# A change to a kernel

A Trainium2 kernel in Tile. Each change is traced through the code before it is run; then its result is given, and at the end why.

## The inputs

From the reference program:

~~~python
D_MODEL = 1024
BATCH = 1
SEQ = 1024
DEPTH = 1
CHUNK = 64
Q_BLOCK = 128
SB_HEAD_DIM = 64
SB_HEADS = D_MODEL // 128
SB_WIDTH = SB_HEADS * SB_HEAD_DIM
SSM_WIDTH = D_MODEL // 2
SSM_GROUP = 16
SSM_GROUPS = SSM_WIDTH // SSM_GROUP
SSM_STATE = 64
N_MEM = 256
XA_HEADS = 4
XA_HEAD_DIM = D_MODEL // XA_HEADS
D_FF = 11 * D_MODEL // 4
CONV_WIDTH = 3
RMS_EPS = 1e-6
IN_WIDTH = 3 * SB_WIDTH + SSM_WIDTH + 2 * D_MODEL
kernel_name = "hybrid_stickbreak_s5_memxattn_convffn"
_drawn_inputs = setup_inputs
def setup_inputs(seed: int = 0) -> dict:
    key = jax.random.key(seed)
    ks = jax.random.split(key, 32)
    L, D, G, P, C = DEPTH, D_MODEL, SSM_GROUPS, SSM_STATE, SSM_GROUP
    gain = lambda k: 1.0 + _normal(k, (L, D), 0.05)
    return {
        "x": _normal(ks[0], (BATCH, SEQ, D), 1.0),
        "mem": _normal(ks[1], (BATCH, N_MEM, D), 1.0),
        "norm_mix_pre": gain(ks[2]),
        "norm_mix_post": gain(ks[3]),
        "w_in": _normal(ks[4], (L, D, IN_WIDTH), D ** -0.5),
        "b_gate": _normal(ks[5], (L, 2 * D), 0.01),
        "ssm_a_re": -0.5 + _normal(ks[6], (L, G, P), 0.01),
        "ssm_a_im": jnp.pi * jnp.arange(P, dtype=jnp.float32)[None, None, :] + _normal(ks[7], (L, G, P), 0.01),
        "ssm_log_dt": jax.random.uniform(ks[8], (L, G), jnp.float32, math.log(1e-3), math.log(1e-1)),
        "ssm_b_re": _normal(ks[9], (L, G, P, C), (2 * C) ** -0.5),
        "ssm_b_im": _normal(ks[10], (L, G, P, C), (2 * C) ** -0.5),
        "ssm_c_re": _normal(ks[11], (L, G, C, P), (2 * P) ** -0.5),
        "ssm_c_im": _normal(ks[12], (L, G, C, P), (2 * P) ** -0.5),
        "ssm_d": _normal(ks[13], (L, SSM_WIDTH), 1.0),
        "ssm_w_glu": _normal(ks[14], (L, SSM_WIDTH, SSM_WIDTH), SSM_WIDTH ** -0.5),
        "ssm_b_glu": _normal(ks[15], (L, SSM_WIDTH), 0.01),
        "w_branch_attn": _normal(ks[16], (L, SB_WIDTH, D), SB_WIDTH ** -0.5),
        "w_branch_ssm": _normal(ks[17], (L, SSM_WIDTH, D), SSM_WIDTH ** -0.5),
        "w_out": _normal(ks[18], (L, D, D), D ** -0.5),
        "norm_xa_pre": gain(ks[19]),
        "norm_xa_post": gain(ks[20]),
        "norm_mem": gain(ks[21]),
        "xa_wq": _normal(ks[22], (L, D, D), D ** -0.5),
        "xa_wk": _normal(ks[23], (L, D, D), D ** -0.5),
        "xa_wv": _normal(ks[24], (L, D, D), D ** -0.5),
        "xa_wo": _normal(ks[25], (L, D, D), D ** -0.5),
        "norm_ffn_pre": gain(ks[26]),
        "norm_ffn_post": gain(ks[27]),
        "ffn_w_up": _normal(ks[28], (L, D, 2 * D_FF), D ** -0.5),
        "ffn_conv_w": _normal(ks[29], (L, CONV_WIDTH, 2 * D_FF), CONV_WIDTH ** -0.5),
        "ffn_conv_b": _normal(ks[30], (L, 2 * D_FF), 0.01),
        "ffn_w_down": _normal(ks[31], (L, D_FF, D), D_FF ** -0.5),
    }
def setup_inputs(seed=0):
    import zlib
    import numpy as np
    out = dict(_drawn_inputs(seed))
    spreads = {}
    factors = {'b_gate': 8.0,
     'ssm_a_re': 64.0,
     'ssm_b_re': 3.708,
     'ssm_b_im': 3.676,
     'ssm_c_re': 3.647,
     'ssm_c_im': 3.682,
     'ssm_b_glu': 33.472,
     'ffn_conv_b': 7.978}
    for name, (base, spread) in spreads.items():
        noise = np.random.default_rng([zlib.crc32(name.encode()), seed]).standard_normal(out[name].shape)
        drawn = base * np.exp(spread * noise) if base else spread * noise
        out[name] = __import__('jax').numpy.asarray(drawn.astype(out[name].dtype))
    for name, factor in factors.items():
        out[name] = (out[name] * factor).astype(out[name].dtype)
    return out
~~~

## The kernel

This version passes the check below. Parts that the changes do not touch are left out, as marked.

~~~python
# ... lines 1 to 3 stand in the diff
import concourse.tile as tile
from concourse import mybir
from concourse.masks import make_identity
from concourse._compat import with_exitstack
F32 = mybir.dt.float32
F32R = mybir.dt.float32r
BF16 = mybir.dt.bfloat16
AF = mybir.ActivationFunctionType
ALU = mybir.AluOpType
AX = mybir.AxisListType
PSUM = bass.MemoryType.PSUM
DRAM = bass.MemoryType.DRAM
P = 128
S = 1024
D = 1024
KT = D // P
NF = 22
EPS = 1e-6
NEG = -1e30
WS = 2
LEAD = 5
AHEAD = 8
EARLY_SSM = (10, 12, 14)
EARLY_ATT = ((15, 1), (3, 5), (7, 13), (2, 4, 6))
TWO_PI = 2.0 * math.pi
PI_CLAMP = 3.1415925
MAGIC = 12582912.0
CW1 = 6.28125
CW2 = 0.0019350051879882812
CW3 = TWO_PI - CW1 - CW2
def bc(ap, axis, shape):
    return ap.unsqueeze(axis).to_broadcast(shape)
@with_exitstack
def kernel_body(ctx: ExitStack, tc: tile.TileContext, a: dict, out: bass.AP, dbg=None):
    nc = tc.nc
    V, G, C, T = nc.vector, nc.gpsimd, nc.scalar, nc.tensor
    dma = nc.sync.dma_start
    const = ctx.enter_context(tc.tile_pool(name="const", bufs=1, side="left"))
    wpool = ctx.enter_context(tc.tile_pool(name="wpool", bufs=6, side="left"))
    dpool = ctx.enter_context(tc.tile_pool(name="dpool", bufs=1, space=DRAM))
    ha = ctx.enter_context(tc.tile_pool(name="ha", bufs=4, side="left"))
# ... lines 45 to 50 stand in the diff
    x1_d = dpool.tile([KT, P, D], F32, name="x1_d")
    x2_d = dpool.tile([KT, P, D], F32, name="x2_d")
    sd = [dpool.tile([7, P, 512], F32, name=f"sd{q}") for q in range(NF // 2)]
    td = [dpool.tile([4, P, 512], F32, name=f"td{q}") for q in range(NF // 2)]
    ident = const.tile([P, P], F32, name="ident")
    make_identity(nc, ident)
    identb = const.tile([P, P], BF16, name="identb")
    V.tensor_copy(identb, ident)
    maskb = const.tile([P, P], BF16, name="maskb")
    G.memset(maskb, 0.0)
    G.affine_select(
        out=maskb, in_=maskb, compare_op=ALU.is_gt, fill=NEG, base=0,
        pattern=[[-1, P]], channel_multiplier=1,
    )
    zcol = const.tile([P, 1], F32, name="zcol")
    G.memset(zcol, 0.0)
    mhalf = const.tile([P, 1], F32, name="mhalf")
    G.memset(mhalf, -0.5)
    bgate = const.tile([P, 16], F32, name="bgate")
    bglu = const.tile([P, 4], F32, name="bglu")
    psum = {}
    @contextmanager
    def banks(**tags):
        outer = dict(psum)
        with tc.tile_pool(name="ps_" + "_".join(tags), bufs=1, space=PSUM, reuse_waits="tile") as pool:
            psum.clear()
            psum.update({t: (pool, w, n) for t, (w, n) in tags.items()})
            yield
        psum.clear()
        psum.update(outer)
    def ps(tag):
        pool, w, n = psum[tag]
        return pool.tile([P, w], F32, tag=tag, name="ps_" + tag, bufs=n)
    def four(tag):
        if psum[tag][1] == 512:
            return [ps(tag) for _ in range(4)]
        t = [ps(tag), ps(tag)]
        return [t[0][:, :512], t[0][:, 512:], t[1][:, :512], t[1][:, 512:]]
    class Halves:
        def __init__(self, tag):
            self.tag, self.rest = tag, []
        def __call__(self):
            if not self.rest:
                t = ps(self.tag)
                self.rest = [t[:, 512:], t[:, :512]]
            return self.rest.pop()
    def f(ap):
        return ap.bitcast(F32)
    def wload(src, n=1024, lo=None):
        ws = wpool.tile([P, 1024], F32, tag="ws", name="ws", bufs=WS)
        wl = wpool.tile([P, 1024], F32R, tag="w", name="wl")
        wh = wpool.tile([P, 1024], F32R, tag="w", name="wh")
        dma(ws[:, :n], src)
        C.copy(wh[:, :n], ws[:, :n])
        if lo == "dma":
            C.mul(wl[:, :n], ws[:, :n], -1.0)
            G.dma_start(wl[:, :n], src, accum_op=ALU.add)
            return wh, wl
        (lo or V).tensor_tensor(wl[:, :n], ws[:, :n], f(wh[:, :n]), op=ALU.subtract)
        return wh, wl
    def mm3(acc, sh, sl, mh, ml, first, last):
        T.matmul(acc, sh, mh, start=first, stop=False)
        T.matmul(acc, sh, ml, start=False, stop=False)
        T.matmul(acc, sl, mh, start=False, stop=last)
    def split(dh, dl, src, lo=None):
        C.copy(dh, src)
        (lo or V).tensor_tensor(dl, src, f(dh), op=ALU.subtract)
    def projT_steps(acc, w, nk, hsl):
        wh, wl = w
        for k in range(nk):
            mh, ml = hsl(k)
            mm3(acc, wh[:, k * P:(k + 1) * P], wl[:, k * P:(k + 1) * P], mh, ml, k == 0, k == nk - 1)
            yield
    def projT(acc, w, nk, hsl):
        drain(projT_steps(acc, w, nk, hsl))
    def projN_steps(acc, chunks, stat, lo=None, order=None, have=None):
        have = {} if have is None else have
        order = order or range(len(chunks))
        for c in order:
            if c not in have:
                have[c] = wload(chunks[c], lo=lo)
            wh, wl = have[c]
            for k2 in range(2):
                k = 2 * c + k2
                for i in range(len(acc)):
                    sh, sl = stat(i, k)
                    mm3(acc[i], sh, sl, wh[:, k2 * 512:(k2 + 1) * 512], wl[:, k2 * 512:(k2 + 1) * 512],
                        c == order[0] and k2 == 0, c == order[-1] and k2 == 1)
                    yield
    def projN(acc, chunks, stat, lo=None):
        for _ in projN_steps(acc, chunks, stat, lo):
            pass
        return acc
    class Fill:
        def __init__(self, steps, count, slots):
            self.steps, self.rate, self.due = steps, count / slots, 0.0
        def __call__(self, slots=1):
            self.due += self.rate * slots
            while self.due >= 1.0:
                self.due -= 1.0
                next(self.steps, None)
    def pump(steps, n=1):
        for _ in range(n):
            next(steps, None)
    def drain(steps):
        for _ in steps:
            pass
# ... lines 158 to 165 left out
        G.tensor_tensor(o, r, mhalf, op=ALU.pow)
# ... lines 167 to 169 left out
        C.activation(xn, xt, AF.Square, accum_out=ss[:, 0:1])
        r = rstd_of(pool, ss)
        V.scalar_tensor_tensor(xn, xt, r, gain, op0=ALU.mult, op1=ALU.mult)
# ... lines 173 to 186 left out
    def h_hi(k, sl):
        return hT[0][k // 4][:, k % 4, sl]
    def h_lo(k, sl):
        return hT[1][k // 4][:, k % 4, sl]
    ra = ExitStack()
    ra.enter_context(banks(m=(512, 4), f=(512, 4)))
    pa = ra.enter_context(tc.tile_pool(name="pa", bufs=1, side="right"))
    r0 = ExitStack()
    p0 = r0.enter_context(tc.tile_pool(name="p0", bufs=1, side="right", reuse_waits="tile"))
# ... lines 196 to 204 left out
    def v_quad(qd, lo=None):
        acc = four("f")
# ... lines 207 to 213 left out
    drain(v_quad(0))
    def gate_early(gi, pool, tag, bufs, lo=G):
        w = wload(a["w_in_T"][8 + gi], lo=lo)
        for h in range(2):
            sl = slice(h * 512, (h + 1) * 512)
            acc = ps("f")
            yield from projT_steps(acc, w, KT, lambda k, sl=sl: (h_hi(k, sl), h_lo(k, sl)))
            gt = pool.tile([P, 512], F32, tag=tag, name="glog", bufs=bufs)
            C.activation(gt, acc, AF.Identity, bias=bgate[:, gi:gi + 1])
            dma(g_d[gi][:, sl], gt)
    U = [pa.tile([P, 8, 8, 16], F32, tag="uy", name=f"U{i}", bufs=4) for i in range(4)]
    def u_half(uh):
        acc = projN(four("mf"[uh]), [a["w_in_N"][1, c] for c in range(4)],
                    lambda i, k: (h_hi(k, slice(4 * uh + i, S, 8)), h_lo(k, slice(4 * uh + i, S, 8))))
# ... lines 228 to 233 left out
    pq = rp.enter_context(tc.tile_pool(name="pq", bufs=1, side="right", reuse_waits="tile"))
# ... lines 235 to 250 left out
    G.tensor_tensor(dt, ec, ldt, op=ALU.pow)
    V.tensor_tensor(xr, a_re, dt, op=ALU.mult)
    V.tensor_scalar(xr8, xr, 8.0, None, op0=ALU.mult)
    G.tensor_tensor(mag, ec, xr, op=ALU.pow)
    G.tensor_tensor(rho, ec, xr8, op=ALU.pow)
# ... lines 256 to 261 left out
    V.tensor_scalar(nq, nq, MAGIC, None, op0=ALU.add)
# ... lines 263 to 292 left out
    V.tensor_tensor(den, a_re, a_re, op=ALU.mult)
    V.tensor_tensor(t32, a_im, a_im, op=ALU.mult)
    V.tensor_tensor(den, den, t32, op=ALU.add)
    V.reciprocal(inv, den)
    V.tensor_tensor(cr, nr, a_re, op=ALU.mult)
    V.tensor_tensor(t32, ni, a_im, op=ALU.mult)
    V.tensor_tensor(cr, cr, t32, op=ALU.add)
    V.tensor_tensor(cr, cr, inv, op=ALU.mult)
    V.tensor_tensor(ci, ni, a_re, op=ALU.mult)
    V.tensor_tensor(t32, nr, a_im, op=ALU.mult)
    V.tensor_tensor(ci, ci, t32, op=ALU.subtract)
    V.tensor_tensor(ci, ci, inv, op=ALU.mult)
# ... lines 305 to 313 left out
    V.tensor_scalar(tx2, b2, sg, None, op0=ALU.mult)
    V.tensor_tensor(X, b1, crb, op=ALU.mult)
    V.tensor_tensor(tx, tx2, cib, op=ALU.mult)
    V.tensor_tensor(X, X, tx, op=ALU.add)
    V.tensor_tensor(Xs, tx2, crb, op=ALU.mult)
    V.tensor_tensor(tx, b1, cib, op=ALU.mult)
    V.tensor_tensor(Xs, Xs, tx, op=ALU.subtract)
# ... lines 321 to 374 left out
    def ssm_front(o, q, fill):
# ... lines 376 to 385 left out
        C.copy(E1, ev)
        C.copy(E2[:, :, 0, :], ev[:, :, 1, :])
# ... lines 388 to 394 left out
        V.tensor_tensor(F1, prb, y1b, op=ALU.mult)
        G.tensor_tensor(tq1, pib, y2b, op=ALU.mult)
        V.tensor_tensor(F1, F1, tq1, op=ALU.add)
        V.tensor_tensor(F2, prb, y2b, op=ALU.mult)
        G.tensor_tensor(tq2, pib, y1b, op=ALU.mult)
        G.tensor_tensor(F2, F2, tq2, op=ALU.subtract)
        fill(2)
        u_ps = ps("m")
        for j in range(4):
            T.transpose(u_ps[:, j * P:(j + 1) * P], U[o][:, 4 * q + j].rearrange("p m c -> p (m c)"), ident)
        Ug = pb.tile([P, 4, P], F32, tag="Ug", name="Ug", bufs=2)
        C.copy(Ug, u_ps.rearrange("p (g j) -> p g j", g=4))
        fill(2)
        b_ps, bs_ps = ps("m"), ps("m")
        for j in range(4):
            T.matmul(b_ps[:, j * P:(j + 1) * P], E1[:, j].rearrange("p h n -> p (h n)"), Ug[:, j],
                     start=True, stop=True)
            T.matmul(bs_ps[:, j * P:(j + 1) * P], E2[:, j].rearrange("p h n -> p (h n)"), Ug[:, j],
# ... lines 413 to 419 left out
        G.tensor_tensor(bp, bp, bt, op=ALU.add)
        r = pb.tile(s3, F32, tag="r", name="r")
        for j in range(4):
            V.tensor_tensor_scan(r[:, j], rho[:, g0 + 4 * q + j:g0 + 4 * q + j + 1].to_broadcast([P, P]),
                                 bp[:, j], 0.0, op0=ALU.mult, op1=ALU.add)
        rc = pb.tile(s3, F32, tag="rc", name="rc", bufs=2)
        rsn = pb.tile(s3, F32, tag="rsn", name="rsn", bufs=2)
        G.memset(rc[:, :, 0:1], 0.0)
        G.memset(rsn[:, :, 0:1], 0.0)
        V.tensor_tensor(rc[:, :, 1:P], r[:, :, 0:P - 1], cq[:, :, 0:P - 1], op=ALU.mult)
        G.tensor_tensor(rsn[:, :, 1:P], r[:, :, 0:P - 1], sq[:, :, 0:P - 1], op=ALU.mult)
        return Ug, rc, rsn, F1, F2
    def ssm_back(o, q, fill, Ug, rc, rsn, F1, F2):
        Tt, y8 = octets[o][3:]
        y_ps = ps("m")
        for j in range(4):
            yo = y_ps[:, j * P:(j + 1) * P]
            T.matmul(yo, Ug[:, j], Tt[:, :, 4 * q + j, :], start=True, stop=False)
            T.matmul(yo, rc[:, j], F1[:, j].rearrange("p m c -> p (m c)"), start=False, stop=False)
            T.matmul(yo, rsn[:, j], F2[:, j].rearrange("p m c -> p (m c)"), start=False, stop=True)
            fill()
        C.activation(y8[:, :, 4 * q:4 * q + 4, :].rearrange("p t g c -> p g t c"),
                     y_ps.rearrange("p (g t c) -> p g t c", g=4, t=8), AF.Gelu_apprx_tanh)
        if q == 0:
            return
        yT.append(pa.tile([P, S], F32, tag="uy", name=f"yT{o}", bufs=4))
        yv = yT[o].rearrange("p (j t) -> p t j", t=8)
        for h in range(2):
            yt_ps = ps("m")
            for t in range(4):
                T.transpose(yt_ps[:, t * P:(t + 1) * P], y8[:, 4 * h + t].rearrange("p g c -> p (g c)"), ident)
            C.copy(yv[:, 4 * h:4 * h + 4, :], yt_ps.rearrange("p (t j) -> p t j", t=4))
    def ssm_fill():
        yield from v_quad(1, lo=V)
        for gi in EARLY_SSM:
            yield from gate_early(gi, pa, "vt", 1, lo=V)
    steps = ssm_fill()
    fill = Fill(steps, 32 + 16 * len(EARLY_SSM), 66)
    pend = []
    for n in range(8):
        if n % 2 == 0:
            ssm_setup(n // 2)
        pend.append((n // 2, n % 2, fill, *ssm_front(n // 2, n % 2, fill)))
        if len(pend) == 2:
            ssm_back(*pend.pop(0))
    ssm_back(*pend.pop(0))
    drain(steps)
    rs.close()
    rg = ExitStack()
    pg = rg.enter_context(tc.tile_pool(name="pg", bufs=1, side="right", reuse_waits="tile"))
    yh = [pg.tile([P, S], F32R, name=f"yh{i}") for i in range(4)]
    yl = [pg.tile([P, S], F32R, name=f"yl{i}") for i in range(4)]
    for i in range(4):
        split(yh[i], yl[i], yT[i])
    for m in range(4):
        w = wload(a["w_glu_T"][m], 512)
        og = pg.tile([P, S], F32, tag="og", name="og", bufs=2)
        for h in range(2):
            sl = slice(h * 512, (h + 1) * 512)
            acc = ps("f")
            projT(acc, w, 4, lambda k: (yh[k][:, sl], yl[k][:, sl]))
            C.activation(og[:, sl], acc, AF.Sigmoid, bias=bglu[:, m:m + 1])
            G.tensor_tensor(og[:, sl], og[:, sl], yT[m][:, sl], op=ALU.mult)
        dma(os_d[m], og)
# ... lines 484 to 609 stand in the diff
    pm = rm.enter_context(tc.tile_pool(name="pm", bufs=1, side="right", reuse_waits="tile"))
    mg = [pm.tile([P, S], F32, name=f"mg{i}") for i in range(KT)]
    rc_ = ExitStack()
    pc = rc_.enter_context(tc.tile_pool(name="pc", bufs=2, side="right", reuse_waits="tile"))
    gates, branch = {}, {}
    early = EARLY_SSM + sum(EARLY_ATT, ())
    def gate(br, d):
        gi = (8 if br == 0 else 0) + d
        if gi in early:
            gates[br, d] = gt = pc.tile([P, S], F32, tag="gt", name="gt", bufs=3)
            dma(gt, g_d[gi])
            C.activation(gt, gt, AF.Sigmoid)
            return
        w = wload(a["w_in_T"][8 + gi])
        gates[br, d] = gt = pc.tile([P, S], F32, tag="gt", name="gt", bufs=3)
        for h in range(2):
            sl = slice(h * 512, (h + 1) * 512)
            acc = ps("f")
            projT(acc, w, KT, lambda k: (h_hi(k, sl), h_lo(k, sl)))
            C.activation(gt[:, sl], acc, AF.Sigmoid, bias=bgate[:, gi:gi + 1])
    def branch_in(br):
        oh, ol = [], []
# ... lines 632 to 637 stand in the diff
            oh.append(th)
            ol.append(tl)
        branch[br] = oh, ol
    def merge(br, d):
        oh, ol = branch[br]
        w = wload(a[("w_bs_T", "w_ba_T")[br]][d], 512)
        gt = gates[br, d]
        for h in range(2):
            sl = slice(h * 512, (h + 1) * 512)
            acc = ps("f")
            projT(acc, w, 4, lambda k: (oh[k][:, sl], ol[k][:, sl]))
            if br == 0:
                V.tensor_tensor(mg[d][:, sl], acc, gt[:, sl], op=ALU.mult)
            else:
                V.tensor_tensor(gt[:, sl], acc, gt[:, sl], op=ALU.mult)
                G.tensor_tensor(mg[d][:, sl], mg[d][:, sl], gt[:, sl], op=ALU.add)
    memT = pc.tile([P, 2, KT, 256], F32R, name="memT", bufs=1)
    def mem_norm():
        gme = gain_row(pc, "g_mem")
        for t in range(2):
            xt = pc.tile([P, D], F32, tag="o32", name="xm")
            dma(xt, a["mem"][t * P:(t + 1) * P, :])
            xn = pc.tile([P, D], F32, tag="o32", name="xmn")
            norm_T(pc, "t", xt, xn, gme,
                   lambda kk: (memT[:, 0, 4 * kk:4 * kk + 4, t * P:(t + 1) * P],
                               memT[:, 1, 4 * kk:4 * kk + 4, t * P:(t + 1) * P]))
    def mem_k(m):
        w = wload(a["xa_wk_T"][m])
        acc = ps("t")[:, :256]
        projT(acc, w, KT, lambda k: (memT[:, 0, k, :], memT[:, 1, k, :]))
        kt32 = pc.tile([P, 512], F32, tag="kv", name="kt32")
        C.copy(kt32[:, :256], acc)
        dma(mk_d[:, m, :], kt32[:, :256])
    def mem_v(dh):
        acc = [ps("t"), ps("t")]
        for _ in projN_steps(acc, [a["xa_wv_N"][dh, c] for c in range(4)],
                             lambda i, k: (memT[:, 0, k, i * P:(i + 1) * P], memT[:, 1, k, i * P:(i + 1) * P])):
            yield
        for i in range(2):
            v32 = pc.tile([P, 512], F32, tag="kv", name="mv32")
            C.copy(v32, acc[i])
            dma(mv_d[:, i, dh * 512:(dh + 1) * 512], v32)
    gate(0, 0)
    branch_in(0)
    mem_norm()
    gate(0, 1)
    for br in range(2):
        for d in range(KT):
            if d + 2 < KT:
                gate(br, d + 2)
            elif br == 0:
                gate(1, d + 2 - KT)
            merge(br, d)
            if br == 0:
                mem_k(d)
            else:
                if d % 4 == 0:
                    vs = mem_v(d // 4)
                pump(vs, 4 if d % 4 < 3 else 99)
        if br == 0:
            branch_in(1)
    rc_.close()
    hb = ctx.enter_context(tc.tile_pool(name="hb", bufs=4, side="left", reuse_waits="tile"))
    mT = []
    for h in range(2):
        mh = hb.tile([P, KT, 512], F32R, tag="hb", name=f"mh{h}")
        ml = hb.tile([P, KT, 512], F32R, tag="hb", name=f"ml{h}")
        for d in range(KT):
            split(mh[:, d], ml[:, d], mg[d][:, h * 512:(h + 1) * 512])
        mT.append((mh, ml))
    rm.close()
    rps = ExitStack()
    rps.enter_context(banks(m=(512, 6), t=(512, 2)))
    class OutProj:
        def __init__(self, pool, h, oT_, wname, xres, gpost, gpre, xout, put):
            self.__dict__.update(locals())
            self.xn = {}
            self.ys = [pool.tile([P, D], F32, tag="y", name="y", bufs=4) for _ in range(4)]
            self.ss = [pool.tile([P, 2], F32, tag="ss2", name="ss2", bufs=8) for _ in range(4)]
        def steps(self, dh, acc, tiles=range(4), lo=G, order=None, have=None):
            tiles = list(tiles)
            yield from projN_steps(acc, [a[self.wname][dh, c] for c in range(4)],
                                   lambda i, k: (self.oT_[0][:, k, tiles[i] * P:(tiles[i] + 1) * P],
                                                 self.oT_[1][:, k, tiles[i] * P:(tiles[i] + 1) * P]),
                                   lo=lo, order=order, have=have)
            for n, i in enumerate(tiles):
# ... lines 724 to 726 left out
        def mm(self, dh, acc, tiles=range(4), lo=G):
            drain(self.steps(dh, acc, tiles, lo))
# ... lines 729 to 750 left out
    p5 = r5.enter_context(tc.tile_pool(name="p5", bufs=1, side="right", reuse_waits="tile"))
# ... lines 752 to 754 left out
    def mix_out(h):
        def put(i, kk, tp):
            split(*(d[:, 4 * kk:4 * kk + 4, i * P:(i + 1) * P] for d in h2[h]), tp)
# ... lines 758 to 767 left out
        for dst, src in ((mk, mk_d), (mv, mv_d)):
# ... lines 769 to 778 left out
    for _ in range(7):
        pump(fin)
        pump(st, 3)
    drain(st)
    drain(fin)
    st = m1.steps(1, four("m"))
    for _ in range(4):
        pump(st, 6)
        pump(ml)
    drain(st)
# ... lines 789 to 799 left out
    for _ in range(6):
        pump(fin)
        pump(st, 4)
    drain(fin)
    drain(st)
    r5.close()
    rps.close()
    rps.enter_context(banks(m=(512, 4), a=(512, 3), t=(512, 1)))
    r6 = ExitStack()
    p6 = r6.enter_context(tc.tile_pool(name="p6", bufs=1, side="right", reuse_waits="tile"))
# ... lines 810 to 812 left out
    p6a = r6a.enter_context(tc.tile_pool(name="p6a", bufs=1, side="right", reuse_waits="tile"))
    have, yu, su, lows, again = {}, {}, {}, {}, [0]
    def wo_chunk(x):
# ... lines 816 to 823 left out
        ws = wpool.tile([P, 1024], F32, tag="ws", name="ws", bufs=WS)
        wl = wpool.tile([P, 1024], F32R, tag="w", name="wl")
        wh = wpool.tile([P, 1024], F32R, tag="w", name="wh")
# ... lines 827 to 830 left out
    def unit(u, tag, plan):
        yu[u] = [p6.tile([P, D], F32, tag="y", name="y", bufs=4) for _ in range(2)]
        su[u] = [p6.tile([P, 2], F32, tag="ss2", name="ss2", bufs=8) for _ in range(2)]
        seq = [(dh, c) for dh, *chunks in plan for c in chunks]
        for n, (dh, c) in enumerate(seq):
# ... lines 836 to 842 left out
            wh, wl = have[dh, c]
# ... lines 844 to 856 left out
        dh, acc = out_of[u]
        ysl = yu[u][i][:, dh * 512:(dh + 1) * 512]
        C.activation(ysl, acc[i], AF.Square, accum_out=su[u][i][:, dh:dh + 1])
# ... lines 860 to 867 left out
        V.scalar_tensor_tensor(y, y, r, xr, op0=ALU.mult, op1=ALU.add)
# ... lines 869 to 871 left out
        C.activation(xr, y, AF.Square, accum_out=ss[:, 0:1])
        yield
        r = rstd_of(p6, ss)
        V.scalar_tensor_tensor(xr, y, r, gfp, op0=ALU.mult, op1=ALU.mult)
# ... lines 876 to 888 left out
        V.reduce_max(mx, sc, axis=AX.X)
# ... lines 890 to 895 left out
        V.tensor_tensor(pt, pt, bc(sm, 2, s3), op=ALU.mult)
# ... lines 897 to 917 left out
    pend = []
    steps = iter(())
    for n, (h, hd, tp) in enumerate((h, hd, tp) for h in range(2) for hd in range(4) for tp in range(2)):
        if n % 4 == 0:
            drain(steps)
            steps = xa_q(*ahead[n]) if n in ahead else unit(0, "m", ((0, 0, 1, 2, 3), (1, 0, 1, 2, 3)))
            fill = Fill(steps, 32, 16)
# ... lines 925 to 929 left out
    drain(steps)
    r6a.close()
    rps.close()
    rps.enter_context(banks(p=(512, 6), t=(512, 2)))
    p6b = r6.enter_context(tc.tile_pool(name="p6b", bufs=1, side="right", reuse_waits="tile"))
# ... lines 935 to 949 left out
    def hi(name, u, src):
        C.copy(hl(name, u)[0], src)
    def low(name, u, src):
        h_, l_ = hl(name, u)
        V.tensor_tensor(l_, src, f(h_), op=ALU.subtract)
# ... lines 955 to 967 left out
        V.tensor_tensor(t3, r11, tp0, op=ALU.subtract)
        tp1 = flip(u, i, 1)
        V.tensor_tensor(r, tp1, r, op=ALU.add)
        V.tensor_tensor(t, r, r11, op=ALU.subtract)
# ... lines 972 to 977 left out
        V.tensor_tensor(s4, f(ah), t, op=ALU.subtract)
        low("S2", u, t)
        yield
        V.tensor_tensor(s4, s4, f(al), op=ALU.add)
# ... lines 982 to 993 left out
    by_hand.enter_context(tc.manual_schedule(engines={mybir.EngineType.PE}))
    def both(u):
        gs = [rows(u, 0), rows(u, 1)]
        for _ in range(4):
            for g in gs:
                pump(g)
    def paced(st, *work):
        for n, go in work:
            pump(st, n)
            go()
        drain(st)
    BACK, ON = (1, 1, 2, 3, 0), (0, 0, 1, 2, 3)
    paced(unit(1, "p", (BACK, ON)), (1, lambda: both(0)), (13, lambda: drain(turn(0, 0))), (4, lambda: drain(turn(0, 1))))
# ... lines 1007 to 1009 left out
    paced(unit(2, "p", (BACK, ON)), (1, lambda: both(1)), (13, lambda: drain(turn(1, 0))), (4, lambda: drain(turn(1, 1))))
    operand(ha, "ha", "S4")
    class Pair:
        def __init__(self, p):
            self.p, self.t = p, {}
            self.wv = None
        def load_g(self):
            self.wg = wpool.tile([P, 1024], F32, tag="ws", name="wg", bufs=WS)
# ... lines 1018 to 1024 left out
        def add(self, name, x, y):
# ... lines 1026 to 1047 left out
        def operand(self, prod):
# ... lines 1049 to 1059 left out
            if prod == 5:
                src = self.add("1", self.wv[:, lo_], self.wg[:, lo_])
            elif prod == 6:
                src = self.add("2", self.wv[:, hi_], self.t["1"])
            elif prod == 7:
                src = self.add("3", self.wv[:, hi_], self.wv[:, lo_])
            else:
                if self.p == 0:
                    t2 = f(ops[0, 6])
                    src = self.add("4", self.add("4a", self.wg[:, hi_], t2[:, 0]), t2[:, 1])
                else:
                    src = self.add("4", self.wg[:, hi_], self.t["2"])
# ... lines 1072 to 1089 left out
    def product(p, prod, cols=FULL):
# ... lines 1091 to 1094 left out
        acc = whole[:, cols]
        alone = prod in (1, 2, 5) or (p, prod) == (0, 4)
        for k in range(4):
            ks = slice(k * P, (k + 1) * P)
            T.matmul(acc, bm[:, 0, ks], q[:, 0, k, cols], start=alone and k == 0, stop=False,
                     skip_group_check=True)
# ... lines 1101 to 1106 left out
        src = acc.rearrange("p (c t) -> p c t", t=P)
# ... lines 1108 to 1122 left out
    drain(turn(2, 0))
    pump(st, 4)
    drain(turn(2, 1))
# ... lines 1126 to 1130 left out
    drain(pairs[0].first(1, 2))
    pump(st, 4)
    drain(pairs[0].first(5, 6))
# ... lines 1134 to 1136 left out
    drain(st)
    uu = ha.tile([P, 4, S], F32, tag="ha", name="uu")
    tail = ExitStack()
    tail.enter_context(tc.manual_schedule(engines={mybir.EngineType.Activation, mybir.EngineType.DVE}))
# ... lines 1141 to 1150 left out
    drain(last37)
# ... lines 1152 to 1154 left out
    drain(g0)
    product(0, 3, PART[0])
    drain(g1)
    product(0, 7, PART[0])
    drain(turn(3, 0))
# ... lines 1160 to 1170 left out
    drain(st)
# ... lines 1172 to 1174 left out
        V.tensor_tensor(block(0, right, b), block(0, right, b), block(1, right, b), op=ALU.add)
# ... lines 1176 to 1178 left out
    p7 = r7.enter_context(tc.tile_pool(name="p7", bufs=1, side="right", reuse_waits="tile"))
# ... lines 1180 to 1198 left out
        C.activation(c, place(p, right), AF.Identity, bias=cw[:, 3, n:n + 1], scale=cw[:, 2, n:n + 1])
# ... lines 1200 to 1207 left out
        V.tensor_tensor(g, g, conv.pop((p, 1)), op=ALU.mult)
    def keep(dst, x, y, op):
        t = p7.tile([P, 512], F32, tag="st", name="st", bufs=5)
        V.tensor_tensor(t, x, y, op=op)
        dma(dst, t)
        return t
    def down_left(q, part):
# ... lines 1215 to 1222 left out
        else:
            s2 = keep(sd[q][5], st_.pop(q), g0[:, h0], ALU.subtract)
# ... lines 1225 to 1274 left out
    def load2():
        prod, q = steps2[len(raws)]
        n = len(raws)
        raw = (p7.tile([P, 2, 512], F32, tag="wv", name="raw") if n == 2 else
               wpool.tile([P, 2, 512], F32, tag="ws" if n < 2 else "w", name="raw", bufs=WS if n < 2 else 6))
# ... lines 1280 to 1284 left out
    def ring_add():
        if len(ring) < 6:
            pool, tag = ((ha, "ha"), (hb, "hb"))[len(ring) in (2, 3, 5)]
            ring.append(pool.tile([P, 2, 2, 2, 512], F32R, tag=tag, name="dn"))
# ... lines 1289 to 1297 left out
        for _ in range(2):
            if len(raws) < min(len(steps2), i + AHEAD + 4, 10 if i < 4 else 999):
                load2()
        for _ in range(2):
# ... lines 1302 to 1321 left out
    rps.enter_context(banks(d=(512, 8)))
    bank_b = [ps("d") for _ in range(4)]
    bank_a = [ps("d") for _ in range(4)]
    for _ in range(6):
# ... lines 1326 to 1339 left out
        for sl in ((slice(0, D),) if t < KT - 1 else (h0, h1)):
# ... lines 1341 to 1353 left out
    i2, t0 = 0, None
    for prod in (2, 1, 5, 6, 3, 7):
        acc = bank_b if prod in (2, 5, 3) else bank_a
        for k in range(NF // 2):
# ... lines 1358 to 1368 left out
            elif i2 == 4:
# ... lines 1370 to 1372 left out
                p8 = r8.enter_context(tc.tile_pool(name="p8", bufs=1, side="right", reuse_waits="tile"))
# ... lines 1374 to 1390 left out
        if prod == 3:
            t0 = tail0()
    drain(t0)
# ... lines 1394 to 1421 left out
    for dst, src in (("g_mix_pre", "norm_mix_pre"), ("g_mix_post", "norm_mix_post"), ("g_xa_pre", "norm_xa_pre"),
                     ("g_xa_post", "norm_xa_post"), ("g_mem", "norm_mem"), ("g_ffn_pre", "norm_ffn_pre"),
                     ("g_ffn_post", "norm_ffn_post")):
        o[dst] = i[src]
    w = i["w_in"]
    o["w_in_T"] = _tile_T(cat([w[:, 0:1024], w[:, 2048:4096]], 1))
# ... lines 1428 to 1463 left out
~~~

## The check

Each version is built for the chip and then run in the instruction-level simulator with its race detector on. The run must end, and the outputs must be finite and agree with the reference within bounds. A version can fail by a data race, a semaphore race, a deadlock, NaN or inf, wrong values, a read of memory that it has not written, or a refusal by the build. The simulator fills memory that was never written with NaN and refuses most reads of bytes that still belong to an earlier tile. Tile gives a tile its slot at its first write; tiles of one tag take their slots in the order in which the code first writes them, while other ready work may be reordered; a deadlock over slots is found when the kernel is built. The race detector takes semaphore waits and drains, with what follows from them, as order. Queue order serves between TensorE's matmuls and transposes, except in the row-tile case below; on another engine it does not order a compute instruction's write after an earlier compute instruction's read, whatever the distance. It also counts as data races, when nothing orders them, two engines on one PSUM bank and 32-partition quadrant, reads included; two matmuls from different row tiles of one tiling mode into one bank and quadrant; and two Pool instructions in which different Q7 cores both read or both write the same 16 partitions, the cores being counted from each operand's start partition. A wait on an engine's compute instruction covers its earlier compute instructions. Most reads of SBUF or PSUM bytes last written under another tensor's name are refused, padding included.

## Change 1, to the kernel above

~~~diff
--- before.py
+++ after.py
@@ -1,3 +1,4 @@
+import heapq
 import math
 from contextlib import ExitStack, contextmanager
 import concourse.bass as bass
@@ -45,6 +46,7 @@
     v_d = dpool.tile([S, 512], F32, name="v_d")
     os_d = dpool.tile([4, P, S], F32, name="os_d")
     oa_d = dpool.tile([4, P, S], F32, name="oa_d")
+    ol_d = dpool.tile([4, P, S], F32, name="ol_d")
     g_d = dpool.tile([16, P, S], F32, name="g_d")
     mk_d = dpool.tile([P, KT, 256], F32, name="mk_d")
     mv_d = dpool.tile([P, 2, D], F32, name="mv_d")
@@ -484,126 +486,208 @@
     rg.close()
     ra.close()
     rb = ExitStack()
-    rb.enter_context(banks(z=(512, 3), w=(512, 2), o=(512, 1), f=(512, 2)))
+    rb.enter_context(banks(z=(512, 2), w=(512, 2), o=(512, 2), f=(512, 2)))
     pat = rb.enter_context(tc.tile_pool(name="pat", bufs=2, side="right", reuse_waits="tile"))
-    qk, vo, half = {}, {}, [None]
-    def qk_proj(pp):
-        Q = [pat.tile([P, S], F32R, tag=f"q{i}", name=f"q{i}") for i in range(2)]
-        K = [pat.tile([P, S], F32R, tag=f"k{i}", name=f"k{i}") for i in range(2)]
-        kl = [pat.tile([P, S], F32R, tag=f"kl{i}", name=f"kl{i}") for i in range(2)]
-        qk[pp] = Q, K, kl
-        for idx, hi, scale in ((4 + pp, K, 1.0), (pp, Q, 0.125)):
-            w = wload(a["w_in_T"][idx])
-            for h in range(2):
-                sl = slice(h * 512, (h + 1) * 512)
-                acc = ps("f")
-                yield from projT_steps(acc, w, KT, lambda k, sl=sl: (h_hi(k, sl), h_lo(k, sl)))
-                ql = None if hi is K else pat.tile([P, 512], F32R, tag="ql", name="ql", bufs=1)
+    rb.enter_context(tc.manual_schedule(engines={mybir.EngineType.PE, mybir.EngineType.Activation,
+                                                 mybir.EngineType.DVE, mybir.EngineType.Pool}))
+    LEAD_Z, LAG_W, STEP = 20.0, 5.0, 0.70
+    events = []
+    def at(t, go):
+        heapq.heappush(events, (t, len(seen), go))
+        seen.append(t)
+    seen = []
+    def all_events():
+        while events:
+            t, _, go = heapq.heappop(events)
+            go(t)
+    class Job:
+        def __init__(self, idx, start, out):
+            self.idx, self.start, self.out = idx, start, out
+        def load(self, t):
+            self.ws = wpool.tile([P, 1024], F32, tag="ws", name="ws", bufs=WS)
+            dma(self.ws, a["w_in_T"][self.idx])
+        def high(self, t):
+            self.wh = wpool.tile([P, 1024], F32R, tag="w", name="wh")
+            C.copy(self.wh, self.ws)
+        def low(self, t):
+            self.wl = wpool.tile([P, 1024], F32R, tag="w", name="wl")
+            V.tensor_tensor(self.wl, self.ws, f(self.wh), op=ALU.subtract)
+        def step(self, t, h, k):
+            sl = slice(h * 512, (h + 1) * 512)
+            if h == 0 and k == 0:
+                self.start()
+            if k == 0:
+                self.acc = ps("f")
+            mm3(self.acc, self.wh[:, k * P:(k + 1) * P], self.wl[:, k * P:(k + 1) * P], h_hi(k, sl), h_lo(k, sl),
+                k == 0, k == KT - 1)
+            if k == KT - 1:
+                self.out(t + STEP + 0.2, h, sl, self.acc)
+    qk, vo, half = {}, {}, {}
+    def qk_tiles(pp):
+        qk[pp] = [[pat.tile([P, S], F32R, tag=f"{n}{i}", name=f"{n}{i}") for i in range(2)] for n in ("q", "k", "kl")]
+    def qk_out(pp, key, scale):
+        def out(t, h, sl, acc):
+            Q, K, kl = qk[pp]
+            hi = K if key else Q
+            def parts(t):
+                ql = None if key else pat.tile([P, 512], F32R, tag="ql", name="ql", bufs=1)
                 for i in range(2):
                     ln, xl = slice(64 * i, 64 * i + 64), slice(64 - 64 * i, 128 - 64 * i)
-                    lo = kl[i][:, sl] if hi is K else ql
+                    lo = kl[i][:, sl] if key else ql
                     C.mul(hi[i][ln, sl], acc[ln], scale)
                     V.scalar_tensor_tensor(lo[ln], acc[ln], scale, f(hi[i][ln, sl]),
                                            op0=ALU.mult, op1=ALU.subtract)
-                    if hi is K:
+                    if key:
                         dma(f(hi[i][xl, sl]), f(hi[i][ln, sl]))
                         dma(f(lo[xl]), f(lo[ln]))
                     else:
                         dma(f(hi[i][xl, sl]), f(lo[ln]))
-    def att_values(pp):
-        v32 = pat.tile([P, KT, P], F32, tag="v32", name="v32", bufs=1)
-        dma(v32, v_d[:, pp * P:(pp + 1) * P].rearrange("(k p) c -> p k c", p=P))
-        vs = []
-        for hd in range(2):
-            vv = pat.tile([P, KT, P], F32R, tag="vv", name="vv")
-            m_, x_ = slice(64 * hd, 64 * hd + 64), slice(64 - 64 * hd, 128 - 64 * hd)
-            src = v32[:, :, 64 * hd:64 * hd + 64]
-            C.copy(vv[:, :, m_], src)
-            G.tensor_tensor(vv[:, :, x_], src, f(vv[:, :, m_]), op=ALU.subtract)
-            vs.append(vv)
-        vo[pp] = vs
-    def att_weights(pp, hd, c, fill):
+            at(t, parts)
+        return out
+    def gate_out(gi):
+        def out(t, h, sl, acc):
+            def put(t):
+                gt = pat.tile([P, 512], F32, tag="glog", name="glog", bufs=2)
+                C.activation(gt, acc, AF.Identity, bias=bgate[:, gi:gi + 1])
+                dma(g_d[gi][:, sl], gt)
+            at(t, put)
+        return out
+    def values(pp, hd):
+        m_, x_ = slice(64 * hd, 64 * hd + 64), slice(64 - 64 * hd, 128 - 64 * hd)
+        def load(t):
+            vo[pp, hd] = vv = pat.tile([P, KT, P], F32R, tag="vv", name="vv")
+            dma(f(vv[:, :, x_]), v_d[:, pp * P + 64 * hd:pp * P + 64 * hd + 64].rearrange("(k p) c -> p k c", p=P))
+        def high(t):
+            vv = vo[pp, hd]
+            C.copy(vv[:, :, m_], f(vv[:, :, x_]))
+        def low(t):
+            vv = vo[pp, hd]
+            V.tensor_tensor(vv[:, :, x_], f(vv[:, :, x_]), f(vv[:, :, m_]), op=ALU.subtract)
+        return load, high, low
+    rows_of = {}
+    def scores(t, n, c, j, n0, n1):
+        (pp, hd), qi = divmod(n, 2), 2 * c + j
         Q, K, kl = qk[pp]
-        ww = []
-        for qi in (2 * c, 2 * c + 1):
-            nk = (qi + 1) * P
-            qs = slice(qi * P, (qi + 1) * P)
-            s1 = pat.tile([P, S], F32, tag="s1", name="s1", bufs=4)
-            s2 = pat.tile([P, S], F32, tag="s2", name="s2", bufs=2)
-            for n0 in range(0, nk, 512):
-                n1 = min(nk, n0 + 512)
-                diag = n1 == nk
-                z = ps("z")[:, :n1 - n0]
-                T.matmul(z, Q[hd][:, qs], K[hd][:, n0:n1], start=True, stop=False, skip_group_check=True)
-                T.matmul(z, Q[hd][:, qs], kl[hd][:, n0:n1], start=False, stop=not diag, skip_group_check=True)
-                if diag:
-                    T.matmul(z[:, n1 - n0 - P:], identb, maskb, start=False, stop=True, skip_group_check=True)
-                C.activation(s2[:, n0:n1], z, AF.Sigmoid, scale=-1.0)
-                C.activation(s1[:, n0:n1], z, AF.Sigmoid)
-                fill()
-            V.tensor_tensor_scan(s2[:, :nk][:, ::-1], s2[:, :nk][:, ::-1], zcol.to_broadcast([P, nk]), 1.0,
-                                 op0=ALU.mult, op1=ALU.add)
-            G.tensor_tensor(s1[:, 0:nk - 1], s1[:, 0:nk - 1], s2[:, 1:nk], op=ALU.mult)
-            ww.append(s1)
-        return ww
-    def att_apply(pp, hd, c, ww, fill):
-        vv = vo[pp][hd]
-        lanes = slice(64 * hd, 64 * hd + 64)
-        xl = slice(64 - 64 * hd, 128 - 64 * hd)
-        o_ps = ps("o")
-        pend_w = []
-        def weigh(kp, wth, wtl):
-            for kt in (2 * kp, 2 * kp + 1):
-                q0 = P if kt == 2 * c + 1 else 0
-                for wt in (wth, wtl):
-                    T.matmul(o_ps[:, q0:256], vv[:, kt], wt[:, (kt % 2) * 256 + q0:(kt % 2) * 256 + 256],
-                             start=(kt == 0 and wt is wth), stop=(kt == 2 * c + 1 and wt is wtl),
-                             skip_group_check=True)
-        for kp in range(c + 1):
-            w_ps = ps("w")
-            for kt in (2 * kp, 2 * kp + 1):
-                for j in range(2):
-                    if kt <= 2 * c + j:
-                        T.transpose(w_ps[:, (kt % 2) * 256 + j * P:(kt % 2) * 256 + (j + 1) * P],
-                                    ww[j][:, kt * P:(kt + 1) * P], ident)
-            wth = pat.tile([P, 512], F32R, tag="wth", name="wth", bufs=3)
-            wtl = pat.tile([P, 512], F32R, tag="wtl", name="wtl", bufs=3)
-            for sl in ((slice(0, 512),) if kp < c else (slice(0, 256), slice(384, 512))):
-                split(wth[:, sl], wtl[:, sl], w_ps[:, sl])
-            fill()
-            if kp > 0:
-                weigh(kp - 1, *pend_w.pop(0))
-            pend_w.append((wth, wtl))
-        fill()
-        weigh(c, *pend_w.pop(0))
-        if c % 2 == 0:
-            half[0] = [pat.tile([P, 512], F32, tag=t, name=t, bufs=2) for t in ("oT", "ox")]
-        oT, ox = half[0]
-        cs_ = slice((c % 2) * 256, (c % 2 + 1) * 256)
-        C.copy(oT[lanes, cs_], o_ps[lanes, 0:256])
-        V.tensor_copy(ox[xl, cs_], o_ps[xl, 0:256])
-        if c % 2:
-            dma(ox[lanes, :], ox[xl, :])
-            G.tensor_tensor(oT[lanes, :], oT[lanes, :], ox[lanes, :], op=ALU.add)
-            dma(oa_d[pp][lanes, (c // 2) * 512:(c // 2 + 1) * 512], oT[lanes, :])
-    def att_fill(pp):
-        if pp < 3:
-            yield from qk_proj(pp + 1)
-        for gi in EARLY_ATT[pp]:
-            yield from gate_early(gi, pat, "glog", 2)
-    steps = qk_proj(0)
-    pend = []
+        nk = (qi + 1) * P
+        diag = n1 == nk
+        qs = slice(qi * P, (qi + 1) * P)
+        z = ps("z")[:, :n1 - n0]
+        T.matmul(z, Q[hd][:, qs], K[hd][:, n0:n1], start=True, stop=False, skip_group_check=True)
+        T.matmul(z, Q[hd][:, qs], kl[hd][:, n0:n1], start=False, stop=not diag, skip_group_check=True)
+        if diag:
+            T.matmul(z[:, n1 - n0 - P:], identb, maskb, start=False, stop=True, skip_group_check=True)
+        w = (n1 - n0) / 512.0
+        def sig(t):
+            if diag:
+                rows_of[n, c, j] = (pat.tile([P, (2 * c + 2) * P], F32, tag=f"s1{c}", name="s1", bufs=2),
+                                    pat.tile([P, S], F32, tag="s2", name="s2", bufs=3))
+            s1, s2 = rows_of[n, c, j]
+            C.activation(s2[:, n0:n1], z, AF.Sigmoid, scale=-1.0)
+            C.activation(s1[:, n0:n1], z, AF.Sigmoid)
+        def scan(t):
+            s2 = rows_of[n, c, j][1]
+            V.tensor_tensor_scan(s2[:, n0:n1][:, ::-1], s2[:, n0:n1][:, ::-1], zcol.to_broadcast([P, n1 - n0]),
+                                 1.0 if diag else s2[:, n1:n1 + 1], op0=ALU.mult, op1=ALU.add)
+        def rest(t):
+            s1, s2 = rows_of[n, c, j]
+            e = n1 - 1 if diag else n1
+            G.tensor_tensor(s1[:, n0:e], s1[:, n0:e], s2[:, n0 + 1:e + 1], op=ALU.mult)
+        t += 0.5 * w + 0.4
+        at(t, sig)
+        at(t + 0.7 * w + 0.2, scan)
+        at(t + 2.2 * w + 0.5, rest)
+    weights_of = {}
+    def transposes(t, n, c, kp):
+        w_ps = ps("w")
+        for kt in (2 * kp, 2 * kp + 1):
+            for j in range(2):
+                if kt <= 2 * c + j:
+                    T.transpose(w_ps[:, (kt % 2) * 256 + j * P:(kt % 2) * 256 + (j + 1) * P],
+                                rows_of[n, c, j][0][:, kt * P:(kt + 1) * P], ident)
+        sls = (slice(0, 512),) if kp < c else (slice(0, 256), slice(384, 512))
+        def high(t):
+            weights_of[n, c, kp] = wth, wtl = [pat.tile([P, 512], F32R, tag=x, name=x, bufs=4) for x in ("wth", "wtl")]
+            for sl in sls:
+                C.copy(wth[:, sl], w_ps[:, sl])
+        def low(t):
+            wth, wtl = weights_of[n, c, kp]
+            for sl in sls:
+                V.tensor_tensor(wtl[:, sl], w_ps[:, sl], f(wth[:, sl]), op=ALU.subtract)
+        at(t + 0.7, high)
+        at(t + 1.4, low)
+    def weigh(t, n, c, kp):
+        pp, hd = divmod(n, 2)
+        if kp == 0:
+            half[n, c] = ps("o")
+        o_ps, vv = half[n, c], vo[pp, hd]
+        for kt in (2 * kp, 2 * kp + 1):
+            q0 = P if kt == 2 * c + 1 else 0
+            for wt in weights_of[n, c, kp]:
+                T.matmul(o_ps[:, q0:256], vv[:, kt], wt[:, (kt % 2) * 256 + q0:(kt % 2) * 256 + 256],
+                         start=(kt == 0 and wt is weights_of[n, c, kp][0]),
+                         stop=(kt == 2 * c + 1 and wt is weights_of[n, c, kp][1]), skip_group_check=True)
+        if kp < c:
+            return
+        def put(t):
+            if c % 2 == 0:
+                half[n] = pat.tile([P, 512], F32, tag="oT", name="oT", bufs=2)
+            oT = half[n]
+            C.copy(oT[:, (c % 2) * 256:(c % 2 + 1) * 256], o_ps[:, :256])
+            if c % 2:
+                lanes, xl = slice(64 * hd, 64 * hd + 64), slice(64 - 64 * hd, 128 - 64 * hd)
+                cols = slice((c // 2) * 512, (c // 2 + 1) * 512)
+                dma(oa_d[pp][lanes, cols], oT[lanes])
+                dma(ol_d[pp][lanes, cols], oT[xl])
+        at(t + 0.9, put)
+    groups = []
+    nz = nt = 0
+    for n in range(8):
+        for c in range(4):
+            for j in range(2):
+                nk = (2 * c + j + 1) * P
+                for n0 in ((512, 0) if nk > 512 else (0,)):
+                    n1 = min(nk, n0 + 512)
+                    groups.append((nz * 8 / 3 - LEAD_Z, scores, (n, c, j, n0, n1), 0.5 * (n1 - n0) / 512 + 0.1))
+                    nz += 1
+            for kp in range(c + 1):
+                groups.append((nt * 3.2, transposes, (n, c, kp), 0.45))
+                groups.append((nt * 3.2 + LAG_W, weigh, (n, c, kp), 0.5))
+                nt += 1
+    groups.sort(key=lambda g: g[0])
+    jobs, fills = [], []
     for pp in range(4):
-        drain(steps)
-        steps = att_fill(pp)
-        fill = Fill(steps, 32 * (pp < 3) + 16 * len(EARLY_ATT[pp]), 52)
-        att_values(pp)
-        for n in range(8):
-            pend.append((pp, n // 4, n % 4, att_weights(pp, n // 4, n % 4, fill)))
-            if len(pend) == 2:
-                att_apply(*pend.pop(0), fill)
-    att_apply(*pend.pop(0), fill)
-    drain(steps)
+        jobs.append([Job(4 + pp, lambda pp=pp: qk_tiles(pp), qk_out(pp, True, 1.0)),
+                     Job(pp, lambda: None, qk_out(pp, False, 0.125))])
+        jobs += [[Job(8 + gi, lambda: None, gate_out(gi))] for gi in EARLY_ATT[pp - 1]] if pp else []
+    jobs += [[Job(8 + gi, lambda: None, gate_out(gi))] for gi in EARLY_ATT[3]]
+    for k, js in enumerate(jobs):
+        seq = [(j, h) for h in range(2) for j in js] if k == 0 else [(j, h) for j in js for h in range(2)]
+        fills += [(j, h, k) for j, h in seq for k in range(KT)]
+    t, nf, begun = 0.0, 0, {}
+    def fill(upto):
+        nonlocal t, nf
+        while nf < min(upto, len(fills)):
+            job, h, k = fills[nf]
+            begun.setdefault(job, t)
+            at(t, lambda t, job=job, h=h, k=k: job.step(t, h, k))
+            t += STEP
+            nf += 1
+    fill(16)
+    for g, (_, go, args, took) in enumerate(groups):
+        at(t, lambda t, go=go, args=args: go(t, *args))
+        if go is weigh and args[1] == 0:
+            begun.setdefault(args[0], t)
+        t += took
+        fill(16 + 4 * (g + 1) if g < 4 else 32 + round((len(fills) - 32) * (g - 3) / (len(groups) - 4)))
+    fill(len(fills))
+    for job, t0 in begun.items():
+        if isinstance(job, Job):
+            for dt_, go in ((-14.0, job.load), (-5.0, job.high), (-3.8, job.low)):
+                at(t0 + dt_, go)
+        else:
+            for dt_, go in zip((-12.0, -5.0, -3.8), values(*divmod(job, 2))):
+                at(t0 + dt_, go)
+    all_events()
     rb.close()
     rm = ExitStack()
     rm.enter_context(banks(f=(512, 6), t=(512, 2)))
@@ -632,6 +716,10 @@
         for i in range(4):
             o32 = pc.tile([P, S], F32, tag="o32", name="o32")
             dma(o32, (os_d, oa_d)[br][i])
+            if br:
+                ox = pc.tile([P, S], F32, tag="o32", name="ox")
+                dma(ox, ol_d[i])
+                V.tensor_tensor(o32, o32, ox, op=ALU.add)
             th = pc.tile([P, S], F32R, tag=f"oh{i}", name="oh", bufs=1)
             tl = pc.tile([P, S], F32R, tag=f"ol{i}", name="ol", bufs=1)
             split(th, tl, o32)
~~~

### Trace

1. The diff, hunk by hunk.
- Imports `heapq`.
- Adds DRAM tile `ol_d`, [4, P, S].
- Replaces the attention section. Banks become z 2, w 2, o 2, f 2, which is 8. `manual_schedule` fixes PE, Activation, DVE and Pool to code order, and code order becomes the pop order of a time heap. New tags are `s1{c}` (2 bufs), `s2` (3), `wth`/`wtl` (4), `oT` (2) and `glog` (2). `vv` is loaded straight by DMA. The scan is cut into chunks, the diagonal chunk first.
- `branch_in(1)` loads `ol_d` and adds it to `o32`.

2. PSUM total. Each tag is 512 fp32 wide, one 2 KiB bank, so 2+2+2+2 = 8 banks. The Trainium skill's PSUM page gives 8 banks per partition. It fits.

3. The chunked scan. Take qi = 5, nk = 768: the chunks are n0 = 512 (n1 = 768, `diag`) and then n0 = 0 (n1 = 512). The second takes `s2[:, n1:n1 + 1]` = s2[:, 512:513] as its initial value, which is the last output of the reversed first scan. Then `rest` uses e = 767 for the diagonal chunk (s2 513..767) and e = 512 for the lower one (s2 1..512). The columns match the old single product s1[0:nk-1] * s2[1:nk]. The scan of the lower chunk writes s2[0:512] only, so column 512 stays. The indices hold.

4. `vv`. The load writes `f(vv[:, :, x_])`, `high` copies it into `m_`, and `low` overwrites `x_` with the difference. Every column of vv is thus written before `weigh`, provided that the events pop in that order: -12, -5 and -3.8 before the head's first weigh. They do.
The output rows of `lanes` carry the high part and those of `xl` the low part. `put` sends them to `oa_d` and `ol_d`, and the last hunk adds the two. Each [lanes, cols] pair covers both heads and both column halves, so `ol_d` is fully written.

5. Slots under fixed code order: could a new tile's first write pop before the last reader of the tile whose slot it takes?
- z: `sig` pops at t + 0.5w + 0.4, and the second score after it no earlier than t + 0.5w + 0.5w' + 0.2. This falls short only for w' = 0.25. There the fills (about 0.95 a group, 0.7 each) leave at most one of the two gaps empty, so it holds.
- w: `low` is at t + 1.4. Two transposes later is at least two transposes, two weighs and some fills, about 4.
- o: `put` is 0.9 after the last weigh; the bank's next user is at least two weighs on.
- s1{c}: scores of (n+1, 0) have key 32n + 12 against transposes of (n, 0) at 32n. For c = 3 it is 32n + 33.3 against 32n + 28.8 at the latest.
- s2: the row three later begins after two whole rows; `rest` is 3.6 after its score at w = 1.
- f: eight steps (5.6) lie between two allocations, and `parts` is 0.9 after the eighth step.
No inversion shows up here.

6. Producers before consumers in the steady state. Does `transposes` of (n, 3) pop after `rest`? The last score of (n, 3) has key 32n + 9.33 and the first transposes 32n + 19.2. At least six groups lie between, about 1.1 each, so about 6.7 against 3.6. `weigh` against `low`: at n = 7, with no scores left, about 2.8 against 1.4. Both hold.

7. The first trip, where the heap starts. `t` is 0.0 and `fill(16)` queues 16 steps at 0, 0.7, ..., 10.5, leaving t = 11.2. For k = 0 the sequence is `[(j, h) for h in range(2) for j in js]`: K h0 (steps 0 to 7), Q h0 (8 to 15), K h1, Q h1. The order looks chosen so that K h0 and Q h0 come before any score.

When are Q's bytes written? In `step`, at k = 7: `self.out(t + STEP + 0.2, h, sl, self.acc)`. `qk_out` then only queues: `at(t, parts)`. The writes `C.mul(hi[i][ln, sl], acc[ln], scale)` and the DMA `dma(f(hi[i][xl, sl]), f(lo[ln]))` sit inside `parts`.
- K h0: step 7 at 4.9, so `parts` at 5.8. Early enough.
- Q h0: step 15 at 10.5, so `parts` at 10.5 + 0.7 + 0.2 = 11.4.

When is the first score? Groups sort by key. The lowest is -20: `scores`, args (0, 0, 0, 0, 128). The loop's first trip queues it with `at(t, ...)` at t = 11.2, immediately after `fill(16)`.

8. Does anything push group 0 past 11.4? `LEAD_Z` only shifts the sort key; the queued time is `t`. Rounding of sixteen additions of 0.7 is far below 0.2. `fill` after group 0 adds steps later, not earlier. `all_events` pops strictly by time, so the score at 11.2 pops before Q's `parts` at 11.4.
`scores` at once issues `T.matmul(z, Q[hd][:, qs], K[hd][:, n0:n1], ...)` with hd = 0 and qs = 0:128. `Q[0]` was made by `qk_tiles(0)` at t = 0, and no instruction before this one in code order has written a byte of it. Both halves, lanes 0..63 (`C.mul`) and 64..127 (the DMA), come only at 11.4.

9. Could later machinery reverse it? Dependencies follow the code as traced: the read comes first and the write would be ordered after it as a write after read. PE is under `manual_schedule` too. So the matmul takes its stationary operand from a tile with no first write, hence without contents or even a slot. Group 1 does not repeat it: group 0 took 0.1625 (w = 0.25, took 0.225), and the four fills that follow bring t past 11.4. To correct that figure: 0.5 * 0.25 + 0.1 = 0.225. Only group 0 is hit, which is enough.

10. Remaining places. `ws` and `w`: a job's load is 14 before its start and `low` 3.8 before, with about 16 steps a job, so two and three jobs in flight fit. `Pool` is used only by `rest` in this section, on SBUF operands, which is legal. In `branch_in`, `o32` and `ox` take the two slots of the tag, and the DVE add follows both loads.

11. Weighing. Steps 2 to 6 and 10 close. Steps 7 and 8 do not: the first score is emitted 0.2 before Q's first half is written, on every schedule. The forecast is a read of an unwritten tile. A lesser possibility is that the same fault is reported as a slot deadlock, since the slot comes only with a write that stands behind the read, or that the builder refuses it outright.

Verdict before the run: it reads memory that it has not written, or goes out of bounds (chance of passing: 6 in 100).

### Result

The version was refused by the build.

~~~text
ValueError: Not enough space for pool "pat" with 114 kb per partition, max_allocated=0 in MemoryType.SB. There was 110.6875 kb per partition left
  Pool allocated at kernel.py:490
  line 1549, in kernel: kernel_body(tc, aps, out)
~~~

## Trying a fix

The build refuses pool "pat": 114 kb per partition asked, 110.6875 left. Counted in KiB: `q`/`k`/`kl` 48, `ql` 2, `glog` 4, `vv` 8, `s1{c}` 20, `s2` 12, `wth` and `wtl` 16, `oT` 4; sum 114. The change raised `wth`/`wtl` to `bufs=4`. A repair must free 3.3125. Three buffers save 4, and by the sort keys `weigh` of one pair (3.2nt + 5) precedes `transposes` two pairs on (3.2nt + 6.4), so even two suffice for order. Also mended is the fault of steps 7 and 8, `self.out(t + STEP + 0.2, ...)`, which the refusal preceded. It also strikes group 4: `fill(32)` ends one STEP after step 31, so score (0, 2, 0, 512, 640) pops 0.2 before `parts` writes Q's second half.

~~~diff
--- before.py
+++ after.py
@@ -522,5 +522,5 @@
                 k == 0, k == KT - 1)
             if k == KT - 1:
-                self.out(t + STEP + 0.2, h, sl, self.acc)
+                self.out(t + STEP - 0.1, h, sl, self.acc)
     qk, vo, half = {}, {}, {}
     def qk_tiles(pp):
@@ -607,5 +607,5 @@
         sls = (slice(0, 512),) if kp < c else (slice(0, 256), slice(384, 512))
         def high(t):
-            weights_of[n, c, kp] = wth, wtl = [pat.tile([P, 512], F32R, tag=x, name=x, bufs=4) for x in ("wth", "wtl")]
+            weights_of[n, c, kp] = wth, wtl = [pat.tile([P, 512], F32R, tag=x, name=x, bufs=3) for x in ("wth", "wtl")]
             for sl in sls:
                 C.copy(wth[:, sl], w_ps[:, sl])
~~~

The pool falls to 110 kb, under 110.6875. With `parts` at 0.6 after a last step and the next group no earlier than 0.7, scores 0 and 4 follow Q's writes. Earlier evacuation only shortens the life of the f banks. The later q/k pairs are written some eight groups or more before use, and their old slots are read out before. Remaining risks are a slot inversion missed in the time heap or a race in the new order; a pass is likely. Chance of passing: 83 in 100.

The patched version passed the check.

The pass confirms that 110 kb fit and that no other fault of the check remains; the patched version was not run on a chip. The patch cures the space fault and gives up the fourth `wth`/`wtl` buffer, the lookahead added there. The `- 0.1` puts `parts` at 11.1, before the score at 11.2, and likewise before group 4. No run tested that line alone, so its need rests on the recount.

## Why change 1 failed

The deciding rule comes from the message: the slot bytes of a pool's tags times their buffers, summed over the tags, must fit the space left. The code supplies the sum.

The replaced code came to 110: 48, `ql` 2, `v32` 4, `vv` 8, `s1` 16, `s2` 8, `wth`/`wtl` 12, `oT`/`ox` 8, `glog` 4. That fitted. The change saved 8 by dropping `v32` and `ox`, but added 4 each for `s1`, `s2` and `wth`/`wtl`.

For the first scores the rule is the check's own: no read of memory not yet written. Before the change, `drain(steps)` finished `qk_proj(0)` before any call of `att_weights`, whatever the timing figures.

On a chip. The build refuses this version, so no program exists and nothing reaches a chip.

The trace in hindsight. No step added up SBUF. Step 1 listed "`s1{c}` (2 bufs), `s2` (3), `wth`/`wtl` (4)" and step 2 summed only PSUM, so the fit of `pat` was assumed. Step 1's "New tags" is also wrong: only `s1{c}` is new, while `s2` and `wth`/`wtl` were there before with one buffer fewer, and `oT` and `glog` with the same two. Printed code was enough: the Trainium skill gives about 208 KiB usable; `wpool` holds 24 for `w` and 8 for `ws`, and `ha` has four slots with a 16 KiB tile, `uu`. That leaves at most 112 before `const`, against 114.

Steps 7 and 8 hold on recount, but no run showed their fault, since the build stopped at the pool. Step 9's "Only group 0 is hit" is false: group 4 reads Q columns 512:640 and is queued 0.7 after step 31, while `parts` came 0.9 after it. Step 5's "at least two transposes, two weighs" misses the start: between the transposes with keys 0 and 6.4 only one weigh (key 5) pops, with two scores (keys 1.33 and 4), and the order still holds. The patched version has neither: `parts` now comes 0.6 after a job's last step of each half.

To carry over. When a change adds tags or buffers to an SBUF pool, add up tile bytes times `bufs` for the old and the new pool and compare with the space left by the pools still open. Do this even when the PSUM banks fit and an ordering fault has already been found.
